# Transformer block: causal attention, gated convolution and SwiGLU feed-forward

A Trainium2 kernel in Tile, and a series of changes to it. Each change is traced through the code, then its result is given.

The kernel normalises the input, projects it in five 512-column chunks, runs eight-head causal attention with rotary embedding, runs a gated depthwise convolution through small Fourier products, and ends with a gated feed-forward layer. Large products are three matmuls over high and low float parts; `feed` splits the streamed weight blocks into such pieces, seven slots deep. Four feed-forward chunks use seven shared half-size products instead of eight, with weight sums formed by Vector and by accumulating DMAs. Side work lives in generators that `spawn` queues and `step()` advances between matmuls, so the code order of writes and reads follows from counting steps. Tile orders accesses and slots from that code order, and `keep_order` fixes the order on each engine.

## The inputs

The reference program's inputs, by name, type and shape:

~~~text
x: float32 [1, 256, 1024]
norm1_g: float32 [1, 1024]
w_in: float32 [1, 1024, 2560]
glu_b: float32 [1, 1024]
q_norm_g: float32 [1, 64]
k_norm_g: float32 [1, 64]
dw_w: float32 [1, 31, 512]
dw_b: float32 [1, 512]
conv_ln_g: float32 [1, 512]
conv_ln_b: float32 [1, 512]
w_out: float32 [1, 1024, 1024]
norm2_g: float32 [1, 1024]
w_gate: float32 [1, 1024, 2816]
w_up: float32 [1, 1024, 2816]
w_down: float32 [1, 2816, 1024]
~~~

## The kernel

This version passes the check below.

~~~python
from contextlib import ExitStack
import numpy as np
import concourse.bass as bass
import concourse.tile as tile
from concourse import mybir
F32 = mybir.dt.float32
F32R = mybir.dt.float32r
I32 = mybir.dt.int32
BF16 = mybir.dt.bfloat16
AF = mybir.ActivationFunctionType
ALU = mybir.AluOpType
AX = mybir.AxisListType
P = 128
D = 1024
T = 256
NT = T // P
KT = D // P
W = 512
H = 8
HD = 64
FF = 2816
NF = FF // P
TAPS = 31
EPS = 1e-6
NB = 47
BW = 2048
PIECE = 1024
WRAP = 60
R3 = 2 * WRAP + 1
COLS = 2 * P + 2 * WRAP
WARM = 18
RAW = 4
WGT = 7
LEAD = 4
HEAD_EXP = 1
HF_WAIT = 3
LN_WAIT = 2
NORM_WAIT = 3
CG_STEP = 6
SQ_STEP = 10
SPECTRA = 21
PW_GAP = 3
K_GAP = 2
Q_GAP = 2
QT_WAIT = 2
KT_WAIT = 3
S_WAIT = 4
GLU0_WAIT = 3
L1 = 8
L2 = 28
W_FIRST = 1
SWAP = 31
SS_WAIT = 4
RES_WAIT = 0
TURN_WAIT = 2
EVICT = 1
LAST = 4
SUMS_WAIT = 6
WIDTHS = (W, W, W, T, W, W)
STARTS = (0, 512, 1024, 1536, 1792, 2304)
SHARED = (1, 2, 4, 5)
HOMES = ("big_h", "big_l", "side")
FIRST_TURN = 3
TURNS = "pppppppppspsppssspssppspssspsspsppspssspsspspspssspspssppppppp"
def _order():
    plain = [("g", 0, z, kh, a) for kh in range(2) for z in range(2) for a in range(2)]
    plain += [("h", 3, 0, kh, a) for kh in range(2) for a in range(2)]
    plain += [("f", f) for f in (*range(4), 12, 13, *range(4, 12), *range(14, NF))]
    units = {"p": iter(plain), "s": iter([("s", c, j) for c in SHARED for j in range(7)])}
    return [next(units[turn]) for turn in TURNS]
def _plan():
    base = 14
    block = {}
    for c, width in enumerate(WIDTHS):
        for z in range(2 if width == W else 1):
            for kh in range(2):
                block[c, z, kh] = base
                base += 1
    loads, sources, homes = list(range(2, 14)), [], {}
    for i in range(14):
        sources += [(i, 0, None, ()), (i, 1, None, (("load",),))]
    quarters = [[block[c, z, kh] for z in range(2) for kh in range(2)] for c in SHARED]
    for n, (b11, b21, b12, b22) in enumerate(quarters):
        for j, b in enumerate((b11, b12, b22)):
            homes[b] = HOMES[(n + j) % 3]
    for kind, *unit in _order():
        if kind != "s":
            i, a = (base + unit[0] // 2, unit[0] % 2) if kind == "f" else (block[tuple(unit[:3])], unit[3])
            if a == 0:
                loads.append(i)
            sources.append((i, a, None, (("load",),) if a else ()))
            continue
        c, j = unit
        n = SHARED.index(c)
        b11, b21, b12, b22 = quarters[n]
        after = (None,) * 4 if n + 1 == len(SHARED) else quarters[n + 1]
        i, add, more, then = ((b11, None, None, None), (b11, b12, (b12, b22), None), (b11, b22, (b11, b21), None),
                              (b21, None, None, "load"), (b12, None, None, after[0]), (b22, None, None, after[2]),
                              (b11, None, None, after[3]))[j]
        if i == b21:
            loads.append(i)
        for a in range(2):
            acts = (("add",) + more,) if more else ()
            if a and then is not None:
                acts += (("load",),) if then == "load" else (("home", then),)
            sources.append((i, a, add, acts))
    return loads, sources, homes, quarters[0]
def _round12(a):
    i = np.ascontiguousarray(a, np.float32).view(np.uint32).astype(np.uint64)
    i = (i + 0x7FF + ((i >> 12) & 1)) & ~np.uint64(0xFFF)
    return i.astype(np.uint32).view(np.float32)
def _parts(a):
    hi = _round12(a)
    return np.stack([hi, a - hi], 1)
def _constants():
    def odd(n, at):
        ang = np.pi * ((np.arange(n // 2)[None, :] * 2 + 1) * np.asarray(at)[:, None] % (2 * n)) / n
        return np.cos(ang), np.sin(ang)
    c, s = odd(T, np.arange(T))
    fwd = _parts(np.concatenate([c, -s], 1).astype(np.float32).reshape(NT, P, T).transpose(1, 0, 2))
    inv = np.zeros((3, P, T))
    inv[0], inv[1] = 2 / T * c.T, -2 / T * s.T
    wrapped = np.arange(TAPS - 1)
    c, s = (2 / WRAP * a.T for a in odd(WRAP, TAPS - 1 + wrapped))
    inv[2, :R3 - 1, :TAPS - 1] = np.concatenate([c, -c, -s, -s], 0)
    inv[2, R3 - 1, :P] = 1
    inv = _parts(inv.astype(np.float32).transpose(1, 0, 2))
    c, s = odd(WRAP, wrapped)
    ends = np.zeros((32, R3 - 1), np.float32)
    ends[32 - len(wrapped):] = np.concatenate([c, -s, c, -s], 1)
    hi = _round12(ends)
    ends = np.concatenate([hi, ends - hi, hi], 0)
    lag = TAPS - 1 - np.arange(TAPS)
    (c, s), (cw, sw) = odd(T, lag), odd(WRAP, lag)
    fw = np.concatenate([c, -s, cw, -sw, -sw, cw], 1).astype(np.float32)
    hi = _round12(fw)
    taps = np.zeros((96, COLS + P), np.float32)
    taps[0:TAPS, :COLS], taps[32:32 + TAPS, :COLS], taps[64:64 + TAPS, :COLS] = hi, hi, fw - hi
    taps[TAPS, COLS:] = taps[32 + TAPS, COLS:] = 1
    out = {"fwd": fwd, "inv": inv, "ends": ends, "taps": taps}
    freq = np.power(np.float32(10000.0), -np.arange(0, HD, 2, dtype=np.float32) / np.float32(HD)).astype(np.float32)
    ang = np.arange(T, dtype=np.float32)[:, None] * freq[None, :]
    cos, sin = np.cos(ang.astype(np.float64)), np.sin(ang.astype(np.float64))
    tab = np.concatenate([cos, cos, -sin, sin], 1).astype(np.float32)
    out["rope"] = np.ascontiguousarray(tab.reshape(NT, P, 2 * HD).transpose(1, 0, 2))
    q, k = np.arange(P)[:, None], np.arange(P)[None, :]
    tri = np.where(k <= q, 0.0, -1e30)
    out["mask"] = np.concatenate([tri, np.zeros((P, P)), tri], 1).astype(np.float32)
    out["ident"] = np.eye(P, dtype=np.float32)
    return out
def keep_order(nc, tc):
    info = lambda: mybir.DependencyInfo(mybir.DependencyClass.NoSync, mybir.DependencyReason.DATA)
    last = {}
    for ins in list(nc.cur_bb.bb.instructions):
        if not hasattr(ins, "engine") or type(ins).__name__.startswith("BassTile"):
            continue
        if ins.engine in last:
            tc.add_manual_dep(ins, last[ins.engine].name, info(), reason="order")
        last[ins.engine] = ins
def build(nc, tc, t):
    with ExitStack() as ctx:
        _build(nc, tc, t, ctx)
    keep_order(nc, tc)
def _build(nc, tc, t, ctx):
    pool = lambda name, bufs=1, **kw: ctx.enter_context(tc.tile_pool(name=name, bufs=bufs, **kw))
    const = pool("const")
    keep = pool("keep")
    raw = pool("raw", RAW)
    wgt = pool("wgt", WGT)
    psum = pool("psum", 1, space=bass.MemoryType.PSUM)
    early_ctx = ExitStack()
    early = early_ctx.enter_context(tc.tile_pool(name="early", bufs=1))
    def mm_bank(name, cols=512):
        return psum.tile([P, cols], F32, name=name, tag="mm", bufs=4)
    def t_bank(name, tag="t"):
        return psum.tile([P, 512], F32, name=name, tag=tag, bufs=2)
    def work(name, tag, bufs, shape=(P, W), dt=F32):
        return early.tile(list(shape), dt, name=name, tag=tag, bufs=bufs)
    def put(pl, name, shape, eng=nc.sync, **kw):
        tl = pl.tile(shape, F32, name="c_" + name, **kw)
        eng.dma_start(tl, t[name])
        return tl
    heads3 = lambda ap: ap.rearrange("p (h d) -> p h d", h=H)
    tasks = []
    now = [0]
    def spawn(gen, wait=0):
        tasks.append([now[0] + wait, gen])
    def step():
        for task in list(tasks):
            while task in tasks and task[0] <= now[0]:
                try:
                    task[0] = now[0] + next(task[1])
                except StopIteration:
                    tasks.remove(task)
        now[0] += 1
    blocks, pieces = {}, []
    loads, sources, homes, first_shared = _plan()
    def load(i):
        if i in homes:
            pl = late_pool[0] if homes[i] == "side" else keep
            r = pl.tile([P, BW], F32, name=f"raw{i}", tag=homes[i])
        else:
            r = raw.tile([P, BW], F32, name=f"raw{i}", tag="raw")
        nc.sync.dma_start(r, t["w"][i - 2])
        blocks[i] = r
    def load_next():
        if loads:
            load(loads.pop(0))
    def split(dst, src, eng):
        nc.scalar.activation(dst[0], src, AF.Copy)
        eng.tensor_tensor(dst[1], src, dst[0].bitcast(F32), op=ALU.subtract)
    def new_piece():
        j = len(pieces)
        pieces.append([wgt.tile([P, PIECE], F32R, name=f"w{s}{j}", tag="w" + s) for s in "hl"])
        return pieces[-1], j
    waiting = []
    late_pool = [None]
    cut = lambda a: slice(a * PIECE, (a + 1) * PIECE)
    def feed(upto):
        while len(pieces) <= min(upto + 1, len(sources) - 1):
            dst, j = new_piece()
            i, a, add, then = sources[j]
            src = blocks[i][:, cut(a)]
            if add is not None:
                nc.vector.tensor_tensor(src, src, blocks[add][:, cut(a)], op=ALU.add)
            nc.scalar.activation(dst[0], src, AF.Copy)
            waiting.append((dst, src, j))
        while waiting and waiting[0][2] <= upto:
            dst, src, j = waiting.pop(0)
            i, a, add, then = sources[j]
            nc.vector.tensor_tensor(dst[1], src, dst[0].bitcast(F32), op=ALU.subtract)
            for what, *args in then:
                if what == "load":
                    load_next()
                elif what == "home":
                    load(args[0])
                else:
                    to, more = args
                    nc.gpsimd.dma_start(blocks[to][:, cut(a)], t["w"][more - 2][:, cut(a)], accum_op=ALU.add)
    def wpart(j, a):
        return [p[:, a * W:(a + 1) * W] for p in pieces[j]]
    def wtile(col, width):
        j, c = divmod(col, PIECE)
        return [p[:, c:c + width] for p in pieces[j]]
    def mm3(out, lhs, rhs, start, stop):
        nc.tensor.matmul(out, lhs[0], rhs[0], start=start, stop=False)
        nc.tensor.matmul(out, lhs[0], rhs[1], start=False, stop=False)
        nc.tensor.matmul(out, lhs[1], rhs[0], start=False, stop=stop)
    def seed(y, v):
        nc.vector.tensor_scalar(y.bitcast(I32), v.bitcast(I32), -0.5, 0x5F3759DF, op0=ALU.mult, op1=ALU.add)
    def newton(y, v, a):
        for _ in range(3):
            nc.gpsimd.tensor_tensor(a, y, y, op=ALU.mult)
            nc.gpsimd.tensor_tensor(a, a, v, op=ALU.mult)
            nc.gpsimd.tensor_scalar(a, a, -0.5, 1.5, op0=ALU.mult, op1=ALU.add)
            nc.gpsimd.tensor_tensor(y, y, a, op=ALU.mult)
    def rsqrt(pl, v, n, name):
        y = pl.tile([P, n], F32, name=name)
        a = pl.tile([P, n], F32, name=name + "a")
        seed(y, v)
        for _ in range(3):
            nc.vector.scalar_tensor_tensor(a, y, -0.5, y, op0=ALU.mult, op1=ALU.mult)
            nc.vector.tensor_tensor(a, a, v, op=ALU.mult)
            nc.vector.scalar_tensor_tensor(y, a, 1.5, y, op0=ALU.add, op1=ALU.mult)
        return y
    zeros = const.tile([P, T], BF16, name="zeros")
    nc.vector.memset(zeros, 0.0)
    one = const.tile([P, 1], F32, name="one")
    nc.vector.memset(one, 1.0)
    table = const.tile([P, 1], F32, name="table")
    g1 = put(const, "g1", [P, KT], nc.scalar)
    nc.scalar.activation(table, one, AF.Sigmoid)
    xT, w0 = [], []
    for j in range(KT // 2):
        r = raw.tile([P, BW], F32, name=f"first{j}", tag="raw")
        for kt in range(2):
            row = r[:, kt * (W + T):(kt + 1) * (W + T)]
            nc.sync.dma_start(row, t["first"][2 * j + kt])
            w0.append(row[:, 0:W])
            xT.append(row[:, W:])
    warm = t_bank("warm")
    for _ in range(WARM):
        nc.tensor.matmul(warm[:, 0:T], zeros[:, 0:P], zeros, start=True, stop=True)
    xh = keep.tile([P, KT, T], F32R, name="xh", tag="big_h")
    xl = keep.tile([P, KT, T], F32R, name="xl", tag="big_l")
    def split_x(kt):
        nc.scalar.activation(xh[:, kt, :], xT[kt], AF.Copy, scale=g1[:, kt:kt + 1])
        yield
        nc.vector.scalar_tensor_tensor(xl[:, kt, :], xT[kt], g1[:, kt:kt + 1], xh[:, kt, :].bitcast(F32),
                                       op0=ALU.mult, op1=ALU.subtract)
        yield
    def split_w(dst, src):
        nc.scalar.activation(dst[0], src, AF.Copy)
        yield
        nc.vector.tensor_tensor(dst[1], src, dst[0].bitcast(F32), op=ALU.subtract)
        yield
    xtok = []
    def load_xtok(i):
        xtok.append(early.tile([P, D], F32, name=f"xtok{i}", tag=("hh", "hl")[i]))
        nc.sync.dma_start(xtok[i], t["xtok"][i])
    for kt in range(KT):
        if kt % 2 == 0:
            dst, _ = new_piece()
        sl = slice(kt % 2 * W, kt % 2 * W + W)
        both = [split_x(kt), split_w([p[:, sl] for p in dst], w0[kt])]
        if kt < W_FIRST:
            both.reverse()
        for _ in range(2):
            for s in both:
                next(s)
        if kt == 1:
            load_next()
            rope = put(early, "rope", [P, NT, 2 * HD])
            gqk = put(early, "gqk", [P, 2, 2 * HD])
        elif kt == 3:
            load_next()
            load_xtok(0)
        elif kt == 5:
            load_xtok(1)
            load_next()
    ident = put(const, "ident", [P, P])
    load_next()
    taps = put(early, "taps", [96, COLS + P], tag="Y", bufs=3)
    dwr = early.tile([96, W], F32, name="dwr", tag="Y", bufs=3)
    nc.sync.dma_start(dwr, t["dw_w"])
    mask = put(early, "mask", [P, 3 * P])
    G = {}
    spans = ((0, P), (P, P), (2 * P, R3 - 1))
    spl = (slice(0, P), slice(P, 3 * P))
    v = early.tile([P, NT + 2 * NT * H], F32, name="v")
    c = early.tile([P, NT + 2 * NT * H], F32, name="c")
    ca = early.tile([P, NT + 2 * NT * H], F32, name="ca")
    v1e = early.tile([P, NT], F32, name="v1e")
    nk = NT * H
    early_part, late_part = slice(0, nk + NT), slice(nk + NT, None)
    by_head = lambda a: {1: a[:, 0:nk].rearrange("p (i h) -> p i h", i=NT),
                         0: a[:, late_part].rearrange("p (i h) -> p i h", i=NT)}
    mq, cqk, rstd1 = by_head(v), by_head(c), c[:, nk:nk + NT]
    sums = early.tile([P, NT, 2], F32, name="sums1")
    cg = early.tile([P, 2, NT, 2 * HD], F32, name="cg")
    def tables_task():
        nc.vector.tensor_tensor(cg, rope[:, None].to_broadcast([P, 2, NT, 2 * HD]),
                                gqk[:, :, None, :].to_broadcast([P, 2, NT, 2 * HD]), op=ALU.mult)
        yield SQ_STEP - CG_STEP
        for i in range(NT):
            for a in range(2):
                sq = work(f"sqx{i}{a}", "sqx", 1)
                nc.scalar.activation(sq, xtok[i][:, a * W:(a + 1) * W], AF.Square, accum_out=sums[:, i, a:a + 1])
        x = v[:, nk:nk + NT]
        nc.gpsimd.tensor_tensor(x, sums[:, :, 0], sums[:, :, 1], op=ALU.add)
        nc.gpsimd.tensor_scalar(x, x, 1.0 / D, EPS, op0=ALU.mult, op1=ALU.add)
        nc.gpsimd.tensor_scalar(v1e, x, EPS, None, op0=ALU.mult)
        yield 2
        G["glub"] = put(early, "glub", [P, 2, W])
        G["cols"] = put(const, "cols", [P, 16])
    def spectra_task():
        tapr = G["tapr"] = early.tile([96, COLS + P], F32R, name="tapr")
        nc.scalar.activation(tapr, taps, AF.Copy)
        dws = G["dws"] = early.tile([96, W], F32R, name="dws")
        nc.scalar.activation(dws, dwr, AF.Copy)
        nc.vector.tensor_tensor(dws[32:64, :], dwr[32:64, :], dws[32:64, :].bitcast(F32), op=ALU.subtract)
        yield PW_GAP
        Ws = G["Ws"] = early.tile([P, 3, W], F32, name="Ws")
        for j, (o, n) in enumerate(spans):
            b = t_bank(f"pw{j}")
            nc.tensor.matmul(b[:n, :], tapr[:, o:o + n], dws, start=True, stop=True)
            nc.scalar.activation(Ws[:n, j, :], b[:n, :], AF.Copy)
            yield 1
    def rope_half(bank, z, i, name):
        hw = HD // 2
        p3 = heads3(bank)
        t1, t2 = (work(f"{name}t{a}{i}", "tmp", 6) for a in "12")
        t23 = heads3(t2)
        tab = lambda a, b: cg[:, z, i, None, a:b].to_broadcast([P, H, b - a])
        nc.vector.tensor_tensor(heads3(t1), p3, tab(0, HD), op=ALU.mult)
        nc.vector.tensor_tensor(t23[:, :, :hw], p3[:, :, hw:], tab(HD, HD + hw), op=ALU.mult)
        nc.vector.tensor_tensor(t23[:, :, hw:], p3[:, :, :hw], tab(HD + hw, 2 * HD), op=ALU.mult)
        sq = work(f"{name}sq{i}", "sq", 2)
        nc.scalar.activation(sq, bank, AF.Square)
        nc.vector.tensor_tensor(t1, t1, t2, op=ALU.add)
        return t1, lambda: nc.vector.tensor_reduce(mq[z][:, i, :], heads3(sq), axis=AX.X, op=ALU.add)
    def root(part):
        seed(c[:, part], v[:, part])
        newton(c[:, part], v[:, part], ca[:, part])
    def mean_square(z):
        for i in range(NT):
            nc.vector.tensor_scalar(mq[z][:, i, :], mq[z][:, i, :], 1.0 / HD, v1e[:, i:i + 1], op0=ALU.mult, op1=ALU.add)
    def k_task(banks):
        kr, totals = [], []
        for i in range(NT):
            t1, total = rope_half(banks[i], 1, i, "k")
            kr.append(t1)
            totals.append(total)
            yield K_GAP
        G["kr"] = kr
        for total in totals:
            total()
        mean_square(1)
        root(early_part)
    def transposed(rs, dst, name):
        for i in range(NT):
            b = t_bank(f"{name}T{i}").rearrange("p (a q) -> p a q", a=4)
            for a in range(4):
                nc.tensor.transpose(b[:, a, :], rs[i][:, a * P:(a + 1) * P], ident)
            nc.scalar.activation(dst[:, :, i * P:(i + 1) * P], b, AF.Copy)
            yield 1
    def first_norm():
        nc.vector.tensor_reduce(v[:, 0:NT], sums, axis=AX.X, op=ALU.add)
        nc.vector.tensor_scalar(v[:, 0:NT], v[:, 0:NT], 1.0 / D, EPS, op0=ALU.mult, op1=ALU.add)
        G["v1e"] = early.tile([P, NT], F32, name="v1e")
        nc.vector.tensor_scalar(G["v1e"], v[:, 0:NT], EPS, None, op0=ALU.mult)
    def q_task(banks):
        kqT = keep.tile([P, 2, 4, T], F32, name="kqT", tag="x2T")
        G["kT"], G["qT"] = kqT[:, 0], kqT[:, 1]
        qr, totals = [], []
        for i in range(NT):
            t1, total = rope_half(banks[i], 0, i, "q")
            totals.append(total)
            qr.append(t1)
            if i == 0:
                yield Q_GAP
        spawn(transposed(qr, G["qT"], "q"), QT_WAIT)
        yield 1
        for i in range(NT):
            r3 = heads3(G["kr"][i])
            nc.vector.tensor_tensor(r3, r3, cqk[1][:, i, :, None].to_broadcast([P, H, HD]), op=ALU.mult)
        spawn(transposed(G["kr"], G["kT"], "k"), KT_WAIT)
        yield 1
        for total in totals:
            total()
        mean_square(0)
        root(late_part)
        G["scq"] = early.tile([P, NT, H], F32, name="scq")
        nc.gpsimd.tensor_scalar(G["scq"], cqk[0], HD ** -0.5, None, op0=ALU.mult)
        for name, shape in (("fwd", [P, 2, NT, T]), ("ends", [96, R3 - 1]), ("inv", [P, 2, 3, T])):
            tl = early.tile(shape, F32R, name=name)
            nc.gpsimd.dma_start(tl, t[name])
            G[name] = tl if name == "ends" else (tl[:, 0], tl[:, 1])
        yield S_WAIT
        G["sums"] = early.tile([P, NT, H], F32, name="sums")
        G["pT"] = [None] * H
        for j in range(H // 2):
            spawn(pair_task(j), 3 * j)
    def pair_task(j):
        banks = [t_bank(f"S{2 * j + a}", "s") for a in range(2)]
        for out, q, k in ((slice(0, P), slice(0, P), slice(0, P)), (slice(P, 3 * P), slice(P, T), slice(0, T))):
            for a in range(2):
                rows = slice(a * HD, (a + 1) * HD)
                nc.tensor.matmul(banks[a][:, out], G["qT"][rows, j, q], G["kT"][rows, j, k], start=True, stop=True)
        for a in range(2):
            spawn(head_task(2 * j + a, banks[a], a), 1)
        yield 0
    def head_task(h, S, odd):
        sm = work(f"sm{h}", "sm", 3, shape=(P, 3 * P))
        mx = work(f"mx{h}", "mx", 4, shape=(P, NT))
        for i in range(NT):
            nc.vector.tensor_tensor_reduce(out=sm[:, spl[i]], in0=S[:, spl[i]], in1=mask[:, spl[i]], op0=ALU.add,
                                           op1=ALU.max, scale=1.0, scalar=-3e38, accum_out=mx[:, i:i + 1])
        bi = work(f"bi{h}", "bi", 4, shape=(P, NT))
        scq = G["scq"]
        nc.vector.scalar_tensor_tensor(bi, mx, -1.0, scq[:, :, h], op0=ALU.mult, op1=ALU.mult)
        yield HEAD_EXP + odd
        p = work(f"p{h}", "p", 3, shape=(P, 3 * P))
        s = G["sums"][:, :, h]
        for i in range(NT):
            nc.scalar.activation(p[:, spl[i]], sm[:, spl[i]], AF.Exp, bias=bi[:, i:i + 1], scale=scq[:, i, h:h + 1],
                                 accum_out=s[:, i:i + 1])
        if h == H - 1:
            nc.scalar.activation(table, one, AF.Silu)
        yield 1
        rec = work(f"rec{h}", "rec", 2, shape=(P, NT))
        nc.vector.reciprocal(rec, s)
        for i in range(NT):
            nc.vector.tensor_scalar(p[:, spl[i]], p[:, spl[i]], rec[:, i:i + 1], 1.0, op0=ALU.mult, op1=ALU.mult)
        yield 2
        b = t_bank(f"pT{h}")
        for a in range(3):
            nc.tensor.transpose(b[:, a * P:(a + 1) * P], p[:, a * P:(a + 1) * P], ident)
        G["pT"][h] = work(f"pTs{h}", f"pTs{h}", 1, shape=(P, 3 * P))
        nc.scalar.activation(G["pT"][h], b[:, 0:3 * P], AF.Copy)
    def gate_task(banks):
        G["sg"] = early.tile([P, NT, W], F32, name="sgt", tag="sg")
        us = []
        for i in range(NT):
            u = work(f"ug{i}", "tmp", 6)
            nc.vector.scalar_tensor_tensor(u, banks[i], rstd1[:, i:i + 1], G["glub"][:, 1, :], op0=ALU.mult, op1=ALU.add)
            us.append(u)
        yield 2
        for i in range(NT):
            nc.scalar.activation(G["sg"][:, i, :], us[i], AF.Sigmoid)
        nc.scalar.activation(table, one, AF.Exp)
    def conv_task(banks):
        hh = early.tile([P, NT, W], F32R, name="hh", tag="hh")
        hl = early.tile([P, NT, W], F32R, name="hl", tag="hl")
        us = []
        for i in range(NT):
            u = work(f"ua{i}", "tmp", 6)
            nc.vector.scalar_tensor_tensor(u, banks[i], rstd1[:, i:i + 1], G["glub"][:, 0, :], op0=ALU.mult, op1=ALU.add)
            nc.vector.tensor_tensor(u, u, G["sg"][:, i, :], op=ALU.mult)
            nc.scalar.activation(hh[:, i, :], u, AF.Copy)
            us.append(u)
            if i:
                nc.vector.tensor_tensor(hl[:, 0, :], us[0], hh[:, 0, :].bitcast(F32), op=ALU.subtract)
            yield 1
        nc.vector.tensor_tensor(hl[:, 1, :], us[1], hh[:, 1, :].bitcast(F32), op=ALU.subtract)
        tail = early.tile([96, W], F32R, name="tail")
        for a, part in enumerate((hh, hh, hl)):
            nc.gpsimd.dma_start(tail[32 * a:32 * a + 32, :], part[96:, 1, :])
        yield HF_WAIT
        fwd = G["fwd"]
        hf = []
        def spectrum(j):
            o, n = spans[j]
            b = t_bank(f"hf{j}", "s")
            for i in range(NT):
                mm3(b[:n, :], [f[:, i, o:o + n] for f in fwd], (hh[:, i, :], hl[:, i, :]), i == 0, i == NT - 1)
            hf.append(b)
        for j in range(2):
            spectrum(j)
            yield 1
        Ws = G["Ws"]
        Y = [work(f"Y{j}", "Y", 3) for j in range(3)]
        nc.sync.dma_start(Y[2][R3 - 1:R3, :], t["dw_b"])
        for j in range(2):
            pa, pb = (work(f"y{a}{j}", "tmp", 6) for a in "ab")
            nc.vector.tensor_tensor(pa, hf[0], Ws[:, j, :], op=ALU.mult)
            nc.vector.tensor_tensor(pb, hf[1], Ws[:, 1 - j, :], op=ALU.mult)
            nc.vector.tensor_tensor(Y[j], pa, pb, op=(ALU.subtract, ALU.add)[j])
        def third():
            b = t_bank("hf2")
            hf.append(b)
            nc.tensor.matmul(b[:R3 - 1, :], G["ends"], tail, start=True, stop=True)
            nc.vector.tensor_tensor(Y[2][:R3 - 1, :], hf[2][:R3 - 1, :], Ws[:R3 - 1, 2, :], op=ALU.mult)
        G["third"] = third
        while "vs" not in G:
            yield 1
        yh = early.tile([P, 3, W], F32R, name="yh", tag="hh")
        yl = early.tile([P, 3, W], F32R, name="yl", tag="hl")
        G["ys"] = [(yh[:n, j, :], yl[:n, j, :]) for j, n in enumerate((P, P, R3))]
        for j in range(3):
            n = P if j < 2 else R3
            split(G["ys"][j], Y[j][:n, :], nc.vector)
    def ln_task():
        inv = G["inv"]
        st = early.tile([P, NT, 6], F32, name="st")
        mv = early.tile([P, NT, 2], F32, name="mv")
        vv = early.tile([P, NT], F32, name="vv")
        cv = [t_bank(f"cv{i}", "s") for i in range(NT)]
        for j in range(2):
            mm3(cv[1], [m[:, j, P:] for m in inv], G["ys"][j], j == 0, False)
        nc.tensor.matmul(cv[1], G["tapr"][:, COLS:], G["dws"], start=False, stop=True)
        for j in range(3):
            mm3(cv[0], [m[:P if j < 2 else R3, j, :P] for m in inv], G["ys"][j], j == 0, j == 2)
        yield 1
        for i in (1, 0):
            nc.vector.bn_stats(st[:, i, :], cv[i])
            nc.vector.bn_aggr(mv[:, i, :], st[:, i, :])
        nc.vector.tensor_scalar(vv, mv[:, :, 1], EPS, None, op0=ALU.add)
        lr = rsqrt(early, vv, NT, "lr")
        nb = early.tile([P, NT], F32, name="nb")
        nc.vector.scalar_tensor_tensor(nb, mv[:, :, 0], -1.0, lr, op0=ALU.mult, op1=ALU.mult)
        yield 3
        yn = []
        for i in range(NT):
            y = work(f"yn{i}", "tmp", 6)
            nc.scalar.activation(y, cv[i], AF.Identity, bias=nb[:, i:i + 1], scale=lr[:, i:i + 1])
            yn.append(y)
        yield LN_WAIT
        cs = early.tile([P, 4, T], F32, name="cs", tag="sg")
        mixh, mixl = G["mix"]
        lng, lnb = G["cols"][:, 8:12], G["cols"][:, 12:16]
        for a2 in range(2):
            b = t_bank(f"cT{a2}").rearrange("p (a q) -> p a q", a=2)
            for a in range(2):
                for i in range(NT):
                    c = 2 * a2 + a
                    nc.tensor.transpose(b[:, a, i * P:(i + 1) * P], yn[i][:, c * P:(c + 1) * P], ident)
            for a in range(2):
                c = 2 * a2 + a
                nc.scalar.activation(cs[:, c, :], b[:, a, :], AF.Silu, scale=lng[:, c:c + 1], bias=lnb[:, c:c + 1])
            sl = slice(4 + 2 * a2, 6 + 2 * a2)
            split((mixh[:, sl, :], mixl[:, sl, :]), cs[:, 2 * a2:2 * a2 + 2, :], nc.vector)
    spawn(tables_task(), CG_STEP)
    spawn(spectra_task(), SPECTRA)
    after = (k_task, q_task, gate_task, conv_task, None)
    unit = 0
    for chunk in range(5):
        banks = [mm_bank(f"p{chunk}{i}") for i in range(NT)]
        for kt in range(KT):
            step()
            feed(unit // 2 + 1 if unit < L1 else (unit + 3) // 2 if unit < L2 else unit // 2 + 3)
            w = wtile(unit * W, W)
            unit += 1
            sls = [slice(i * P, (i + 1) * P) for i in range(NT)]
            order = [(i, a) for i in range(NT) for a in range(3)]
            if W_FIRST < unit <= SWAP:
                order = [(0, 0), (0, 2), (1, 0), (1, 2), (0, 1), (1, 1)]
            for i, a in order:
                nc.tensor.matmul(banks[i], (xh, xh, xl)[a][:, kt, sls[i]], w[a % 2], start=kt == 0 and a == 0,
                                 stop=kt == KT - 1 and a == 2 - (order[-1][1] == 1))
        if after[chunk]:
            spawn(after[chunk](banks))
    vs = G["vs"] = early.tile([P, NT, W], F32, name="vs", tag="sg")
    nc.scalar.activation(vs[:, 0, :], banks[0], AF.Copy, scale=rstd1[:, 0:1])
    nc.scalar.activation(vs[:, 1, :], banks[1], AF.Copy, scale=rstd1[:, 1:2])
    G["third"]()
    mix = G["mix"] = [keep.tile([P, KT, T], F32R, name="mix" + s, tag="big_" + s) for s in "hl"]
    O = [None, None]
    for pair in range(H // 2):
        step()
        if pair % 2 == 0:
            O[pair // 2] = mm_bank(f"O{pair // 2}").rearrange("p (a q) -> p a q", a=2)
        for i in range(NT):
            for odd in range(2):
                h = 2 * pair + odd
                o = O[pair // 2][odd * HD:(odd + 1) * HD, pair % 2, i * P:]
                nc.tensor.matmul(o, vs[:, i, h * HD:(h + 1) * HD], G["pT"][h][:, i * T:i * T + T - i * P],
                                 start=i == 0, stop=i == 1)
        if pair % 2:
            sl = slice(pair - 1, pair + 1)
            split([m[:, sl, :] for m in mix], O[pair // 2], nc.vector)
    spawn(ln_task())
    x2 = keep.tile([P, NT, D], F32, name="x2", tag="x2T")
    for i in range(NT):
        nc.sync.dma_start(x2[:, i, :], t["xtok"][i])
    ffn = {"r": None}
    tok = lambda i: slice(i * P, (i + 1) * P)
    ticks = [0]
    def product(bank, lhs, w, start, stop, on=False):
        for a, (l, r) in enumerate(((lhs[0], w[0]), (lhs[0], w[1]), (lhs[1], w[0]))):
            nc.tensor.matmul(bank, l, r, start=start and a == 0, stop=stop and a == 2, skip_group_check=on)
        ticks[0] += 1
        if ticks[0] % 2 == 0:
            step()
    po = {}
    sums2 = const.tile([P, NT, 2], F32, name="sums2")
    def residual_task(i, n):
        cols = slice(n * W, n * W + W)
        nc.vector.tensor_tensor(x2[:, i, cols], po[i, n], x2[:, i, cols], op=ALU.add)
        sq = ffn["late"].tile([P, W], F32, name=f"sq{i}{n}", tag="sum", bufs=4)
        nc.scalar.activation(sq, x2[:, i, cols], AF.Square, accum_out=sums2[:, i, n:n + 1])
        yield 0
    def turn_task(n):
        g2 = G["cols"][:, 0:8]
        turned = []
        for a2 in range(2):
            b = t_bank(f"x2T{n}{a2}").rearrange("p (a q) -> p a q", a=2)
            for a in range(2):
                k = 4 * n + 2 * a2 + a
                for i in range(NT):
                    nc.tensor.transpose(b[:, a, tok(i)], x2[:, i, k * P:(k + 1) * P], ident)
            for a in range(2):
                k = 4 * n + 2 * a2 + a
                nc.scalar.activation(ffn["h"][:, k, :], b[:, a, :], AF.Copy, scale=g2[:, k:k + 1])
                nc.vector.scalar_tensor_tensor(ffn["l"][:, k, :], b[:, a, :], g2[:, k:k + 1],
                                               ffn["h"][:, k, :].bitcast(F32), op0=ALU.mult, op1=ALU.subtract)
                turned.append((k, b[:, a, :]))
        for k, b in turned:
            nc.scalar.activation(ffn["full"][:, k, :], b, AF.Copy, scale=g2[:, k:k + 1])
        yield 0
    step()
    at = 20
    for k in range(4):
        feed(at + LEAD)
        for i in range(NT):
            for n in range(2):
                if k == 0:
                    po[i, n] = mm_bank(f"po{i}{n}")
                product(po[i, n], [m[:, k, tok(i)] for m in mix], wpart(at, n), k == 0, False)
        at += 1
    early_ctx.close()
    late = ffn["late"] = late_pool[0] = pool("late")
    xg = late.tile([P, 2, KT, T], F32R, name="g2")
    ffn["h"], ffn["l"] = xg[:, 0], xg[:, 1]
    ffn["full"] = late.tile([P, KT, T], F32, name="full", tag="side")
    for n in range(2):
        for i in range(NT):
            for k in range(4):
                if i == 0 and k % 2 == 0:
                    feed(at + k // 2 + LEAD)
                product(po[i, n], [m[:, 4 + k, tok(i)] for m in mix], wpart(at + k // 2, k % 2), False, k == 3)
            spawn(residual_task(i, n), RES_WAIT)
            if n and i == 0:
                spawn(turn_task(0))
        at += 2
    spawn(turn_task(1), TURN_WAIT)
    acts = late.tile([P, 2, NF, T], F32R, name="act")
    load(first_shared[0])
    load(first_shared[2])
    def norm2_task():
        v2 = late.tile([P, NT], F32, name="v2")
        nc.vector.tensor_tensor(v2, sums2[:, :, 0], sums2[:, :, 1], op=ALU.add)
        nc.vector.tensor_scalar(v2, v2, 1.0 / D, EPS, op0=ALU.mult, op1=ALU.add)
        ffn["r"] = rsqrt(late, v2, NT, "rstd2")
        yield 0
    def silu(name, src, i, width=W):
        s = late.tile([P, W], F32, name=name, tag="sf", bufs=3)
        nc.scalar.activation(s[:, :width], src, AF.Silu, scale=ffn["r"][:, i:i + 1])
        return s
    def turned(c, i, u, nf):
        b = t_bank(f"aT{c}{i}").rearrange("p (a q) -> p a q", a=4)
        for a in range(nf):
            nc.tensor.transpose(b[:, a, :], u[:, a * P:(a + 1) * P], ident)
        f0 = STARTS[c] // P
        hi, lo = (acts[:, z, f0:f0 + nf, tok(i)] for z in range(2))
        nc.scalar.activation(hi, b[:, 0:nf, :], AF.Copy)
        yield 1
        nc.vector.tensor_tensor(lo, b[:, 0:nf, :], hi.bitcast(F32), op=ALU.subtract)
    def times(c, i, src, s, width=W):
        u = late.tile([P, W], F32, name=f"ac{c}{i}", tag="ac", bufs=2)
        nc.vector.scalar_tensor_tensor(u[:, :width], src, ffn["r"][:, i:i + 1], s[:, :width],
                                       op0=ALU.mult, op1=ALU.mult)
        return u
    def gate2_task(c, banks, width):
        ffn["s", c] = [silu(f"sf{c}{i}", banks[i][:, :width], i, width) for i in range(NT)]
        yield 0
    def up2_task(c, banks, width):
        ups = []
        for i in range(NT):
            ups.append(times(c, i, banks[i][:, W - width:] if width < W else banks[i], ffn["s", c][i], width))
            yield 1
        yield 0 if c else FIRST_TURN
        for i in range(NT):
            yield from turned(c, i, ups[i], width // P)
    def part(name):
        return late.tile([P, W], F32, name=name, tag="sum", bufs=4)
    more = late.tile([P, 2, 2, 4, P], F32R, name="xs")
    spare = [acts[:, z, NF - 4:, :].rearrange("p f (b q) -> p (f b) q", b=2).rearrange("p (s k) q -> p s k q", s=2)
             for z in range(2)]
    xs = [[(spare[z], more[:, z])[j // 2][:, j % 2] for j in range(4)] for z in range(2)]
    def xsums_task():
        a = ffn["full"]
        A11, A12, A21, A22 = (a[:, 4 * kh:4 * kh + 4, tok(i)] for i in range(NT) for kh in range(2))
        s = [part(f"xs{j}").rearrange("p (k q) -> p k q", k=4) for j in range(4)]
        for j, (p, q, op) in enumerate(((A21, A22, ALU.subtract), (s[0], A11, ALU.subtract),
                                        (A11, A21, ALU.subtract), (A12, s[1], ALU.add))):
            nc.vector.tensor_tensor(s[j], p, q, op=op)
        load(first_shared[3])
        yield 1
        for j in range(4):
            nc.scalar.activation(xs[0][j], s[j], AF.Copy)
        yield 2
        for j in range(4):
            nc.vector.tensor_tensor(xs[1][j], s[j], xs[0][j].bitcast(F32), op=ALU.subtract)
            yield 1
    S = {}
    def copied(name, bank):
        S[name] = part(name)
        nc.scalar.activation(S[name], bank, AF.Copy)
        yield 0
    def gate_first(c, bank):
        g = part(f"c11{c}")
        nc.vector.tensor_tensor(g, bank, S["s1"], op=ALU.add)
        yield 1
        S["g0"] = silu(f"sg0{c}", g, 0)
    def up_first(c, V):
        u = part(f"c12{c}")
        nc.vector.tensor_tensor(u, V, S["s2"], op=ALU.subtract)
        u = times(c, 0, u, S["g0"])
        yield 2
        yield from turned(c, 0, u, 4)
    def up_second(c, bank):
        S["u1"] = part(f"c22{c}")
        nc.vector.tensor_tensor(S["u1"], S["s5"], bank, op=ALU.subtract)
        yield 0
    def gate_second(c, bank):
        g = silu(f"sg1{c}", bank, 1)
        yield 1
        u = times(c, 1, S["u1"], g)
        yield 2
        yield from turned(c, 1, u, 4)
    g = (ffn["h"], ffn["l"])
    block = lambda kh, i: [[z[:, 4 * kh + k, tok(i)] for z in g] for k in range(4)]
    xsum = lambda j: [[z[j][:, k, :] for z in xs] for k in range(4)]
    U, V, Wb, banks = {}, {}, {}, {}
    def plain_unit(c, z, kh, half):
        if kh == half == 0:
            banks[z] = [mm_bank(f"fg{c}{z}{i}") for i in range(NT)]
        for k in (2 * half, 2 * half + 1):
            for i in range(NT):
                product(banks[z][i], [a[:, 4 * kh + k, tok(i)] for a in g], wpart(at, k % 2),
                        kh == k == 0, kh == 1 and k == 3)
        if kh == half == 1:
            if WIDTHS[c] == W:
                spawn((gate2_task, up2_task)[z](c, banks[z], W), EVICT)
            else:
                spawn(gate2_task(c, banks[0], T), EVICT)
                spawn(up2_task(c, banks[0], T), EVICT + 1)
    def shared_unit(c, j):
        if j == 0:
            U[c], V[c] = (t_bank(f"{n}{c}", "s") for n in "UV")
        if j == 3:
            Wb[c] = t_bank(f"W{c}")
        lhs = (lambda: block(0, 0), lambda: xsum(0), lambda: xsum(1), lambda: block(1, 0), lambda: xsum(2),
               lambda: xsum(3), lambda: block(1, 1))[j]()
        bank = (U, V, U, Wb, U, V, U)[j][c]
        start = j in (0, 1, 3)
        for k in range(4):
            if k == 2:
                feed(at + 1 + LEAD)
            product(bank, lhs[k], wpart(at + k // 2, k % 2), start and k == 0, k == 3, not start)
        spawn((lambda: copied("s1", U[c]), lambda: copied("s5", V[c]), lambda: copied("s2", U[c]),
               lambda: gate_first(c, Wb[c]), lambda: up_second(c, U[c]), lambda: up_first(c, V[c]),
               lambda: gate_second(c, U[c]))[j](), EVICT)
    pd = {}
    def row(f, i, n, w):
        if f == 0:
            pd[i, n] = mm_bank(f"pd{i}{n}")
        product(pd[i, n], [acts[:, z, f, tok(i)] for z in range(2)], w, f == 0, f == NF - 1)
    spawn(norm2_task(), SS_WAIT)
    spawn(xsums_task(), SUMS_WAIT)
    last = {}
    for kind, *unit in _order():
        feed(at + LEAD)
        if kind in "gh":
            plain_unit(*unit)
        elif kind == "s":
            shared_unit(*unit)
            at += 1
        elif unit[0] < NF - LAST:
            for i in range(NT):
                for n in range(2):
                    row(unit[0], i, n, wpart(at, n))
        else:
            last[unit[0]] = at
        at += 1
    for i in range(NT):
        for n in range(2):
            for f in range(NF - LAST, NF):
                row(f, i, n, wpart(last[f], n))
            o = late.tile([P, W], F32, name=f"o{i}{n}", tag="sum", bufs=4)
            nc.vector.tensor_tensor(o, pd[i, n], x2[:, i, n * W:n * W + W], op=ALU.add)
            nc.sync.dma_start(t["out"][i][:, n * W:n * W + W], o)
def _layout(a):
    A = {k: np.asarray(v) for k, v in a.items()}
    x = A["x"][0]
    w_in = A["w_in"][0]
    chunks = [w_in[:, 512:1024], w_in[:, 0:512], w_in[:, 2048:2560], w_in[:, 1536:2048], w_in[:, 1024:1536]]
    parts = []
    for c in chunks:
        c = c.reshape(2, 4, P, W).transpose(0, 2, 1, 3)
        parts.append(c.reshape(2, P, BW))
    wo = A["w_out"][0].reshape(2, 4, P, 2, W)
    parts.append(wo[0].reshape(2, 2, P, D).transpose(0, 2, 1, 3).reshape(2, P, BW))
    parts.append(wo[1].transpose(2, 1, 0, 3).reshape(2, P, BW))
    gate, up = (A[n][0].reshape(2, 4, P, FF) for n in ("w_gate", "w_up"))
    cut = lambda w, kh, a, b: w[kh, :, :, a:b].transpose(1, 0, 2)
    for a, width in zip(STARTS, WIDTHS):
        if width == W:
            for w in (gate, up):
                for kh in range(2):
                    parts.append(cut(w, kh, a, a + W).reshape(1, P, BW))
        else:
            for kh in range(2):
                both = np.concatenate([cut(w, kh, a, a + width) for w in (gate, up)], 2)
                parts.append(both.reshape(1, P, BW))
    parts.append(A["w_down"][0].reshape(NF // 2, 2, P, D).transpose(0, 2, 1, 3).reshape(NF // 2, P, BW))
    colize = lambda v: v.reshape(-1, P).T
    rep = lambda v: np.broadcast_to(v, (P,) + v.shape)
    gqk = []
    for n in ("q_norm_g", "k_norm_g"):
        g = A[n][0]
        gqk.append(np.concatenate([g, g[32:], g[:32]]))
    return {
        "w": np.concatenate(parts, 0)[2:],
        "first": np.concatenate([w_in[:, 512:1024].reshape(KT, P, W), x.T.reshape(KT, P, T)], 2),
        "xtok": x.reshape(NT, P, D),
        "g1": colize(A["norm1_g"][0]),
        "cols": np.concatenate([colize(A["norm2_g"][0]), colize(A["conv_ln_g"][0]), colize(A["conv_ln_b"][0])], 1),
        "glub": rep(A["glu_b"][0].reshape(2, W)),
        "gqk": rep(np.stack(gqk)),
        "dw_w": np.tile(np.concatenate([A["dw_w"][0], A["dw_b"]], 0), (3, 1)),
        "dw_b": A["dw_b"],
    }
def kernel(**inputs):
    import concourse.bacc as _bacc
    from concourse.bass_utils import run_bass_kernel_spmd as _run
    arrays = {**_layout(inputs), **_constants()}
    nc = _bacc.Bacc("TRN2", target_bir_lowering=False, num_devices=1)
    arrays = {k: np.ascontiguousarray(v) for k, v in arrays.items()}
    t = {k: nc.dram_tensor(k, v.shape, mybir.dt.from_np(v.dtype), kind="ExternalInput").ap() for k, v in arrays.items()}
    t["out"] = nc.dram_tensor("out", (NT, P, D), F32, kind="ExternalOutput").ap()
    with tile.TileContext(nc) as tc:
        build(nc, tc, t)
    r = _run(nc, [arrays], core_ids=[0])
    o = np.asarray(r.results[0]["out"])
    return np.ascontiguousarray(o).reshape(1, T, D)
~~~

## The check

Each version is built for the chip and then run in the instruction-level simulator with its race detector on. The run must end, and the outputs must be finite and agree with the reference within bounds. A version can fail by a data race (a PSUM bank conflict among them), a semaphore race, a deadlock, NaN or inf, wrong values, a read of memory that it has not written, or a refusal by the build. The simulator fills memory that was never written with NaN and refuses most reads of bytes that still belong to an earlier tile. Tile gives a tile its slot at its first write; tiles of one tag take their slots in the order in which the code first writes them, while other ready work may be reordered; a deadlock over slots is found when the kernel is built.

## Change 1, to the kernel above

~~~diff
--- before.py
+++ after.py
@@ -58,16 +58,23 @@
 SUMS_WAIT = 6
 WIDTHS = (W, W, W, T, W, W)
 STARTS = (0, 512, 1024, 1536, 1792, 2304)
-SHARED = (1, 2, 4, 5)
+SHARED = (1, 4, 5)
 HOMES = ("big_h", "big_l", "side")
 FIRST_TURN = 3
-TURNS = "pppppppppspsppssspssppspssspsspsppspssspsspspspssspspssppppppp"
 def _order():
-    plain = [("g", 0, z, kh, a) for kh in range(2) for z in range(2) for a in range(2)]
-    plain += [("h", 3, 0, kh, a) for kh in range(2) for a in range(2)]
-    plain += [("f", f) for f in (*range(4), 12, 13, *range(4, 12), *range(14, NF))]
-    units = {"p": iter(plain), "s": iter([("s", c, j) for c in SHARED for j in range(7)])}
-    return [next(units[turn]) for turn in TURNS]
+    chunk = lambda c: [("g", c, z, kh, a) for z in range(2) for kh in range(2) for a in range(2)]
+    rows = lambda a, b: [("f", f) for f in range(a, b)]
+    order = [("g", 0, z, kh, a) for kh in range(2) for z in range(2) for a in range(2)]
+    def stage(c, others):
+        for j in range(8):
+            if j < 7:
+                order.append(("s", c, j))
+            order.append(others[j])
+    stage(1, chunk(2))
+    order.extend(("h", 3, 0, kh, a) for kh in range(2) for a in range(2))
+    stage(4, rows(0, 8))
+    stage(5, rows(8, 16))
+    return order + rows(16, NF)
 def _plan():
     base = 14
     block = {}
~~~

The change drops chunk 2 from `SHARED`, computes it with plain products interleaved with chunk 1's shared products, and builds the unit order from `stage` calls instead of `TURNS`. Two things are to be checked: whether every `acts` row that `row` reads has already been written by `turned`, and whether the three `sf` slots suffice while `gate2_task`, `gate_first` and `gate_second` tiles overlap.

Each unit of `_order()` before the four deferred rows issues four products, and `product` calls `step()` after every second one, so unit u (from 0) holds steps 2u and 2u+1. A task spawned after it with `EVICT` first runs at step 2u+3. `gate_second`, and `up2_task` for chunk 2, end their `turned` writes at 2u+7. The rows of chunks 0 to 4 are complete at steps 24, 47, 51, 60 and 85, from units 7, 20, 22, 26 and 39. Their first rows 0, 4, 8, 12 and 14 are read in units 28, 36, 43, 51 and 55. Chunk 5 ends at step 115, in unit 57, and rows 18 to 21 are deferred past unit 58. Every read follows its write.

Chunk 0's `sf` tiles are last read at steps 17 and 18. `gate_first` writes `sg01` at step 32, and `gate2_task` writes `sf20` and `sf21` at 33: three tiles live. `up_first` reads `sg01` at 39, so `gate_second` finds a slot for `sg11` at 43, read at 44. `sf20` and `sf21` are read at 47 and 48, before chunk 3's pair at 55. Three slots suffice.

Verdict: it passes the check.

Result: the version passed the check.

## Change 2, to the kernel above

~~~diff
--- before.py
+++ after.py
@@ -59,15 +59,29 @@
 WIDTHS = (W, W, W, T, W, W)
 STARTS = (0, 512, 1024, 1536, 1792, 2304)
 SHARED = (1, 2, 4, 5)
+BY_DMA = (('T4', 'T6'), ('T4', 'T6'), ('T4', 'T6'), ('T4', 'T6'))
 HOMES = ("big_h", "big_l", "side")
 FIRST_TURN = 3
-TURNS = "pppppppppspsppssspssppspssspsspsppspssspsspspspssspspssppppppp"
+STAGES = (
+    (None, ('A',), ''),
+    (1, ('h', '0', '2'), 'psppspspspspsps'),
+    (2, ('12', '4'), 'spspspspsss'),
+    (4, ('6', '8', '10'), 'spspspspspsps'),
+    (5, ('14', '16'), 'spspspspsss'),
+    (None, ('18', '20'), ''),
+)
 def _order():
-    plain = [("g", 0, z, kh, a) for kh in range(2) for z in range(2) for a in range(2)]
-    plain += [("h", 3, 0, kh, a) for kh in range(2) for a in range(2)]
-    plain += [("f", f) for f in (*range(4), 12, 13, *range(4, 12), *range(14, NF))]
-    units = {"p": iter(plain), "s": iter([("s", c, j) for c in SHARED for j in range(7)])}
-    return [next(units[turn]) for turn in TURNS]
+    units = {"A": [("g", 0, z, kh, a) for kh in range(2) for z in range(2) for a in range(2)],
+             "h": [("h", 3, 0, kh, a) for kh in range(2) for a in range(2)]}
+    for c in (1, 2, 4, 5):
+        units[f"g{c}"] = [("g", c, z, kh, a) for z in range(2) for kh in range(2) for a in range(2)]
+    order = []
+    for c, others, turns in STAGES:
+        plain = iter([u for o in others for u in (units[o] if o in units else [("f", int(o)), ("f", int(o) + 1)])])
+        shared = iter(range(7))
+        order.extend(("s", c, next(shared)) if turn == "s" else next(plain) for turn in turns)
+        order.extend(plain)
+    return order
 def _plan():
     base = 14
     block = {}
@@ -94,13 +108,16 @@
         n = SHARED.index(c)
         b11, b21, b12, b22 = quarters[n]
         after = (None,) * 4 if n + 1 == len(SHARED) else quarters[n + 1]
-        i, add, more, then = ((b11, None, None, None), (b11, b12, (b12, b22), None), (b11, b22, (b11, b21), None),
-                              (b21, None, None, "load"), (b12, None, None, after[0]), (b22, None, None, after[2]),
-                              (b11, None, None, after[3]))[j]
+        dma = BY_DMA[n]
+        add = {1: b12, 2: b22, 4: b22, 6: b21}.get(j) if f"T{j}" not in dma else None
+        i = (b11, b11, b11, b21, b12, b22, b11)[j]
+        more = [("add", b, x) for t, b, x in {0: [("T1", b11, b12)], 1: [("T2", b11, b22), ("T4", b12, b22)],
+                                              2: [("T6", b11, b21)]}.get(j, []) if t in dma]
+        then = (None, None, None, "load", after[0], after[2], after[3])[j]
         if i == b21:
             loads.append(i)
         for a in range(2):
-            acts = (("add",) + more,) if more else ()
+            acts = tuple(more)
             if a and then is not None:
                 acts += (("load",),) if then == "load" else (("home", then),)
             sources.append((i, a, add, acts))
@@ -803,10 +820,11 @@
                lambda: gate_first(c, Wb[c]), lambda: up_second(c, U[c]), lambda: up_first(c, V[c]),
                lambda: gate_second(c, U[c]))[j](), EVICT)
     pd = {}
+    rows = [unit[1] for unit in _order() if unit[0] == "f"]
     def row(f, i, n, w):
-        if f == 0:
+        if f == rows[0]:
             pd[i, n] = mm_bank(f"pd{i}{n}")
-        product(pd[i, n], [acts[:, z, f, tok(i)] for z in range(2)], w, f == 0, f == NF - 1)
+        product(pd[i, n], [acts[:, z, f, tok(i)] for z in range(2)], w, f == rows[0], f == rows[-1])
     spawn(norm2_task(), SS_WAIT)
     spawn(xsums_task(), SUMS_WAIT)
     last = {}
@@ -817,7 +835,7 @@
         elif kind == "s":
             shared_unit(*unit)
             at += 1
-        elif unit[0] < NF - LAST:
+        elif unit[0] not in rows[-LAST:]:
             for i in range(NT):
                 for n in range(2):
                     row(unit[0], i, n, wpart(at, n))
@@ -826,7 +844,7 @@
         at += 1
     for i in range(NT):
         for n in range(2):
-            for f in range(NF - LAST, NF):
+            for f in rows[-LAST:]:
                 row(f, i, n, wpart(last[f], n))
             o = late.tile([P, W], F32, name=f"o{i}{n}", tag="sum", bufs=4)
             nc.vector.tensor_tensor(o, pd[i, n], x2[:, i, n * W:n * W + W], op=ALU.add)
~~~

The change replaces `TURNS` with per-chunk `STAGES`, selects the accumulating DMAs through `BY_DMA`, and takes the first and last down-projection rows from the order. Two things are to be checked: whether `turned` has written chunk 4's `acts` rows for both token tiles before `row` reads them in the next stage, and whether the `fg3` banks are released to the `pd` banks without a cycle of waits.

Each unit of `_order()` before the four deferred rows holds two steps, so unit u (from 0) holds 2u and 2u+1, and a task spawned after it with `EVICT` starts at 2u+3. Chunk 4's products 5 and 6 are units 44 and 46, and row 14 is unit 48. `up_first` writes token tile 0 at steps 93 and 94. `gate_second` runs Silu at 95, `times` at 96, and `turned` only at 98 and 99, inside unit 49. Unit 48 calls `row(14, 1, 0)` after step 96, so its matmul reads `acts[:, z, 14, tok(1)]` two steps before any instruction writes it. Tile has no write to order it behind, and `act` lies in `late`, opened after `early_ctx.close()`: the bytes still hold an early tile's data.

The `fg3` banks are sound: `up2_task` reads them at steps 30 and 31, and those Vector reads need nothing that TensorE issues after the `pd` matmuls.

A second fault comes later: with product 5 of chunk 5 in unit 56, `turned` runs at step 117, after the final loop has read rows 18 to 21 of tile 0, which still hold `xs` sums. Unit 48 precedes that loop.

Verdict: it reads memory that it has not written, or goes out of bounds.

Result: the version read memory that it had not written, or went out of bounds.

~~~text
RuntimeError: Attempt to read data for sbuf tensor act_1181 (id: 225) accessed memory that's potentially conflicting with
  - fwd_440 (line 453, 
~~~

## Change 3, to the kernel above

~~~diff
--- before.py
+++ after.py
@@ -59,15 +59,29 @@
 WIDTHS = (W, W, W, T, W, W)
 STARTS = (0, 512, 1024, 1536, 1792, 2304)
 SHARED = (1, 2, 4, 5)
+BY_DMA = (('T4', 'T6'), ('T4', 'T6'), ('T4', 'T6'), ('T4', 'T6'))
 HOMES = ("big_h", "big_l", "side")
 FIRST_TURN = 3
-TURNS = "pppppppppspsppssspssppspssspsspsppspssspsspspspssspspssppppppp"
+STAGES = (
+    (None, ('A',), ''),
+    (1, ('h', '0', '2'), 'psppspspspspsps'),
+    (2, ('12', '4'), 'spspspspsss'),
+    (4, ('6', '8'), 'spspspspsss'),
+    (5, ('10', '14'), 'sspsspspsps'),
+    (None, ('16', '18', '20'), ''),
+)
 def _order():
-    plain = [("g", 0, z, kh, a) for kh in range(2) for z in range(2) for a in range(2)]
-    plain += [("h", 3, 0, kh, a) for kh in range(2) for a in range(2)]
-    plain += [("f", f) for f in (*range(4), 12, 13, *range(4, 12), *range(14, NF))]
-    units = {"p": iter(plain), "s": iter([("s", c, j) for c in SHARED for j in range(7)])}
-    return [next(units[turn]) for turn in TURNS]
+    units = {"A": [("g", 0, z, kh, a) for kh in range(2) for z in range(2) for a in range(2)],
+             "h": [("h", 3, 0, kh, a) for kh in range(2) for a in range(2)]}
+    for c in (1, 2, 4, 5):
+        units[f"g{c}"] = [("g", c, z, kh, a) for z in range(2) for kh in range(2) for a in range(2)]
+    order = []
+    for c, others, turns in STAGES:
+        plain = iter([u for o in others for u in (units[o] if o in units else [("f", int(o)), ("f", int(o) + 1)])])
+        shared = iter(range(7))
+        order.extend(("s", c, next(shared)) if turn == "s" else next(plain) for turn in turns)
+        order.extend(plain)
+    return order
 def _plan():
     base = 14
     block = {}
~~~

The change replaces `TURNS` with a per-chunk `STAGES` table that fixes how down-projection rows and shared products interleave, and adds a `BY_DMA` constant. Two things are to be checked: whether `turned` writes each chunk's `acts` rows before `row` reads them, and whether the `pd` banks can take the `mm` slots of the `fg3` banks once `gate2_task` and `up2_task` have read them.

Each unit of `_order()` before the four deferred rows holds two steps, 2u and 2u+1, and a task spawned with `EVICT` starts at 2u+3. Chunk 0's `turned` writes end at step 24, and row 0 is unit 15. Chunk 3's end at 34, and row 12 is unit 24. For shared chunks `gate_second` ends at 2u+7: chunks 1, 2 and 4 close with units 22, 33 and 44, so at steps 51, 73 and 95, while rows 4, 8 and 14 are units 28, 39 and 52. Chunk 5's tile 0 ends at step 112. Its tile 1 ends at 117, during the first deferred block, which reads tile 0 only. Every row is written first.

The `mm` tag has four slots. `fg300` and `fg301` take those of `fg000` and `fg001`; `pd00` and `pd01` those of `fg010` and `fg011`, read at 17 and 18. `pd10` follows step 30's read of `fg300`. `pd11` stands before step 31's read of `fg301` and waits for it. That Vector read needs matmuls of unit 13, a Silu of step 29 and an `ac` slot freed at 23, nothing behind `pd11`, so no circle forms.

Verdict: it passes the check.

Result: the version passed the check.

## Change 4, on top of change 3

~~~diff
--- before.py
+++ after.py
@@ -108,13 +108,16 @@
         n = SHARED.index(c)
         b11, b21, b12, b22 = quarters[n]
         after = (None,) * 4 if n + 1 == len(SHARED) else quarters[n + 1]
-        i, add, more, then = ((b11, None, None, None), (b11, b12, (b12, b22), None), (b11, b22, (b11, b21), None),
-                              (b21, None, None, "load"), (b12, None, None, after[0]), (b22, None, None, after[2]),
-                              (b11, None, None, after[3]))[j]
+        dma = BY_DMA[n]
+        add = {1: b12, 2: b22, 4: b22, 6: b21}.get(j) if f"T{j}" not in dma else None
+        i = (b11, b11, b11, b21, b12, b22, b11)[j]
+        more = [("add", b, x) for t, b, x in {0: [("T1", b11, b12)], 1: [("T2", b11, b22), ("T4", b12, b22)],
+                                              2: [("T6", b11, b21)]}.get(j, []) if t in dma]
+        then = (None, None, None, "load", after[0], after[2], after[3])[j]
         if i == b21:
             loads.append(i)
         for a in range(2):
-            acts = (("add",) + more,) if more else ()
+            acts = tuple(more)
             if a and then is not None:
                 acts += (("load",),) if then == "load" else (("home", then),)
             sources.append((i, a, add, acts))
@@ -817,10 +820,11 @@
                lambda: gate_first(c, Wb[c]), lambda: up_second(c, U[c]), lambda: up_first(c, V[c]),
                lambda: gate_second(c, U[c]))[j](), EVICT)
     pd = {}
+    rows = [unit[1] for unit in _order() if unit[0] == "f"]
     def row(f, i, n, w):
-        if f == 0:
+        if f == rows[0]:
             pd[i, n] = mm_bank(f"pd{i}{n}")
-        product(pd[i, n], [acts[:, z, f, tok(i)] for z in range(2)], w, f == 0, f == NF - 1)
+        product(pd[i, n], [acts[:, z, f, tok(i)] for z in range(2)], w, f == rows[0], f == rows[-1])
     spawn(norm2_task(), SS_WAIT)
     spawn(xsums_task(), SUMS_WAIT)
     last = {}
@@ -831,7 +835,7 @@
         elif kind == "s":
             shared_unit(*unit)
             at += 1
-        elif unit[0] < NF - LAST:
+        elif unit[0] not in rows[-LAST:]:
             for i in range(NT):
                 for n in range(2):
                     row(unit[0], i, n, wpart(at, n))
@@ -840,7 +844,7 @@
         at += 1
     for i in range(NT):
         for n in range(2):
-            for f in range(NF - LAST, NF):
+            for f in rows[-LAST:]:
                 row(f, i, n, wpart(last[f], n))
             o = late.tile([P, W], F32, name=f"o{i}{n}", tag="sum", bufs=4)
             nc.vector.tensor_tensor(o, pd[i, n], x2[:, i, n * W:n * W + W], op=ALU.add)
~~~

The change derives each shared unit's additions and accumulating DMAs from `BY_DMA`, and takes the first, last and deferred down-projection rows from `_order()`. Two things are to be checked: whether the `add` and `acts` entries give `b11` and `b12` the right sums at each of the seven units, and whether `rows[0]`, `rows[-1]` and `rows[-LAST:]` match the order in which the `pd` banks accumulate.

`quarters` lists `b11, b21, b12, b22`, and every `BY_DMA` entry holds T4 and T6. The `add` lookup therefore yields `b12` at unit 1, `b22` at unit 2 and None elsewhere. `more` keeps `("add", b12, b22)` at unit 1 and `("add", b11, b21)` at unit 2. `feed` adds on Vector before it splits a half, and issues the accumulating DMA after the low part has been taken. The pieces are b11; b11+b12; b11+b12+b22; b21; b12+b22; b22; b11+b12+b22+b21. Each half gets one DMA sum, on bytes that Tile has already seen read, and the later read of the half is ordered behind it. Each unit has the sum it needs.

`rows` is 0 to 3, 12, 13, 4 to 11, then 14 to 21. `rows[0]` is 0, the row that creates each `pd` bank and starts it. `rows[-LAST:]` is 18 to 21, exactly what the unit loop stores in `last`, and the final loop multiplies them in that order, so `rows[-1]`, 21, is the last product into each bank. Each `pd` tile is 512 fp32, its own bank, so no start clears another sum.

Verdict: it passes the check.

Result: the version passed the check.
